# A change to a kernel

A Trainium2 kernel in raw Bass. Each change is traced through the code before it is run; then its result is given, and at the end why.

## The inputs

From the reference program:

~~~python
D_MODEL = 1024
BATCH = 1
SEQ = 256
DEPTH = 2
CHUNK = 64
LEFT_CHUNKS = 8
BAND = (LEFT_CHUNKS + 1) * CHUNK
HEAD_DIM = 64
N_HEADS_A = 8
N_HEADS_C = 8
WIDTH_A = N_HEADS_A * HEAD_DIM
WIDTH_C = N_HEADS_C * HEAD_DIM
POOL_WINDOWS = (2, 4, 8, 16)
N_POOL_GROUPS = 4
POOL_GROUP_DIM = 128
WIDTH_B = N_POOL_GROUPS * POOL_GROUP_DIM
REL_CLIP = 128
N_REL = 2 * REL_CLIP + 1
N_BRANCHES = 3
D_FF = 2816
Q_BLOCK = 128
N_MOD = 9
EPS = 1e-6
NEG_INF = -1e30
SPLIT_SIZES = (WIDTH_A, WIDTH_A, WIDTH_A, WIDTH_B, WIDTH_C, WIDTH_C, WIDTH_C, N_HEADS_C, N_BRANCHES * D_MODEL)
D_IN = sum(SPLIT_SIZES)
SPLIT_POINTS = tuple(int(p) for p in np.cumsum(SPLIT_SIZES)[:-1])
HEADS_PER_GROUP = 8
DILATION_GROUPS = ((128, 1), (512, 4), (2048, 16))
N_GROUPS = len(DILATION_GROUPS)
N_ATTN_HEADS = N_GROUPS * HEADS_PER_GROUP
QKV_WIDTH = N_ATTN_HEADS * HEAD_DIM
ATTN_OUT = HEADS_PER_GROUP * HEAD_DIM
CONV_WIDTH = D_MODEL
CONV_K = 3
NUM_BUCKETS = 32
MAX_DISTANCE = 2048
BLOCK = 128
def setup_inputs(seed=0):
    out = dict(first_inputs(seed))
    for name, value in second_inputs(seed + 1).items():
        if name != "x":
            out[name + "_2"] = value
    return out
def setup_inputs(seed=0):
    import zlib
    import numpy as np
    out = dict(_drawn_inputs(seed))
    spreads = {}
    factors = {'qk_gain': 7.405, 'pool_scale': 3.37}
    for name, (base, spread) in spreads.items():
        noise = np.random.default_rng([zlib.crc32(name.encode()), seed]).standard_normal(out[name].shape)
        drawn = base * np.exp(spread * noise) if base else spread * noise
        out[name] = __import__('jax').numpy.asarray(drawn.astype(out[name].dtype))
    for name, factor in factors.items():
        out[name] = (out[name] * factor).astype(out[name].dtype)
    return out
~~~

## The kernel

This version passes the check below. Parts that the changes do not touch are left out, as marked.

~~~python
from contextlib import ExitStack
import numpy as np
import concourse.bass as bass
from concourse import mybir
F32 = mybir.dt.float32
F32R = mybir.dt.float32r
ALU = mybir.AluOpType
ACT = mybir.ActivationFunctionType
AX_X = mybir.AxisListType.X
P = 128
D = 1024
S = 256
# ... lines 13 to 24 left out
STAGES = [("f", ("a", "b")[layer // 2], "f")[sub] for layer in range(4) for sub in range(3)]
# ... lines 26 to 30 left out
def ffn_units():
    gate, up, down, n = [], [], [], 0
    for i, parts in enumerate(PARTS):
        gate.append(n)
        up.append(n + parts)
        n += 2 * parts
# ... lines 37 to 47 left out
G_A, WA, WC, WO_A = 20, 28, 30, 32
# ... lines 49 to 61 left out
WCONV, G_B, WATTN, WO_B = 22, 38, 42, 44
# ... lines 63 to 67 left out
HEADS = {"a": 16, "b": 8}
TURNS = {"a": 1, "b": 3}
TURN_STEP, VALUE_STEP = {"a": 2, "b": 1}, {"a": 3, "b": 2}
HALVES_AT = {"f": ((4, 7), (10, 12), (15, 17), (20, 22), (24, 26), (28, 30)),
# ... lines 72 to 77 left out
SPLIT = {"f": (0, 1, 2, 3, 4, 5), "a": (1, 2, 3), "b": (0, 1, 2, 3, 4, 5)}
# ... lines 79 to 81 left out
    def __init__(self, sem, per, start=0):
        self.sem, self.start = sem, start
        self.base = [start + sum(per[k] for k in STAGES[:s]) for s in range(len(STAGES) + 1)]
    def at(self, s, k):
        return self.base[s] + k
def build(nc, t, out):
    ctx = ExitStack()
    with ctx:
        def sb(name, shape, dt=F32):
            return ctx.enter_context(nc.sbuf_tensor(name, shape, dt))
        def ps(name, shape):
            return ctx.enter_context(nc.psum_tensor(name, shape, F32))
        def signal(name, f=0, a=0, b=0, start=0):
            return Signal(ctx.enter_context(nc.semaphore(name)), {"f": f, "a": a, "b": b}, start)
        proj_at = -(-nc.sbuf_base // 32) * 32
        proj = sb("proj", [P, 32, S])
        w_extra = nc.alloc_sbuf_tensor_at("w_extra", [P, 2, 2, 2048], F32R, offset=proj_at)
# ... lines 99 to 104 left out
        first_w = nc.alloc_sbuf_tensor_at("first_w", [P, 4, 8, 512], F32, offset=w_both_at)
        ada_sum = sb("ada_sum", [P, 512])
        y_at = -(-nc.sbuf_base // 32) * 32
        y = sb("y", [P, 8, 2, S], F32R)
        probs_odd = nc.alloc_sbuf_tensor_at("probs_odd", [P, 1152], F32, offset=y_at + 4 * 2 * S * 4)
        logits_odd = nc.alloc_sbuf_tensor_at("logits_odd", [P, 768], F32, offset=y_at + (4 * 2 * S + 1152) * 4)
# ... lines 111 to 113 left out
        tok = sb("tok", [P, TT, 1536])
        temp = sb("temp", [P, 1152])
        probs_t = sb("probs_t", [P, 1152])
        bias_at = -(-nc.sbuf_base // 32) * 32
# ... lines 118 to 123 stand in the diff
        c_act = sb("c_act", [P, 2, 8])
        squares = sb("squares", [P, TT, 2])
        norms = sb("norms", [P, 3, TT])
        var, root, rstd = norms[:, 0, :], norms[:, 1, :], norms[:, 2, :]
        ones_r = sb("ones_r", [P, 1], F32R)
# ... lines 129 to 132 left out
        cum_both = nc.alloc_sbuf_tensor_at("cum_both", [P, S], F32R, offset=bias_at + 4 * S)
# ... lines 134 to 158 left out
        def h_count(s, tt, half, merged=0):
# ... lines 160 to 186 left out
        def logit_places(kind, m):
            if kind == "b":
                return (ada_sum[:, 0:384], logits_odd[:, :]) if m % 2 else (temp[:, 0:384], temp[:, 384:1152])
# ... lines 190 to 194 left out
            return (probs_odd if m % 2 else probs_t)[:, :]
        turned = [acc[:, 1536:1920], stat[:, 0:384]]
        def ada_pieces(s, p):
            place = ada_in_y if STAGES[s] == "a" or (STAGES[s] == "b" and p >= 4) else ada_in_bias
# ... lines 199 to 206 stand in the diff
            if STAGES[s] == "a" and p == 5:
                return bank[2][:, :]
            at = 512 * {"a": (0, 0, 1, 2, 3), "b": (0, 1, 2, 0, 1, 3)}[STAGES[s]][p]
            return acc[:, at:at + 512]
# ... lines 211 to 214 left out
        for s, kind in enumerate(STAGES):
# ... lines 216 to 229 left out
        acc_done = signal("acc_done", 3, 12, 9)
        seed_landed = signal("seed_landed", 6 * 16, 6 * 16, 6 * 16)
        ada_part = signal("ada_part", 6 * 8, 6 * 8, 6 * 8)
# ... lines 233 to 238 stand in the diff
        squares_ready = signal("squares_ready", 4, 4, 4)
        var_ready = signal("var_ready", 2, 2, 2)
        root_ready = signal("root_ready", 2, 2, 2)
# ... lines 242 to 282 left out
        heads = {"a": 16, "b": 8}
# ... lines 284 to 301 left out
        first_landed = [[signal(f"first_landed{q}_{part}") for part in range(2)] for q in range(4)]
# ... lines 303 to 320 left out
        table_rows = bass.AP(tensor=table_store.tensor, offset=P - 1,
                             ap=[[P * TAB, 40], [TAB - 1, P], [1, S]])
        table_groups = [bass.AP(tensor=table_store.tensor, offset=P - 1 + (20 * half + 8) * P * TAB,
                                ap=[[P * TAB, 4], [TAB - 1, P], [4 * P * TAB, 3], [1, S]]) for half in range(2)]
        tables = nc.dram_tensor("tables", (40, TAB), F32, kind="Internal").ap()
        block = ctx.enter_context(nc.Block())
# ... lines 327 to 368 left out
        def ada_pairs(s):
            layer = s // 3
            own = [("gate", layer, (3 * (s % 3) + 2) * D + 512 * j) for j in range(2)]
            if s == 11:
                return own
            after, sub = (s + 1) // 3, (s + 1) % 3
            return (own + [("shift", after, 3 * sub * D + 512 * j) for j in range(2)]
                    + [("scale", after, (3 * sub + 1) * D + 512 * j) for j in range(2)])
        items, item_of = [], {}
        for s, kind in enumerate(STAGES):
            for k in range(UNITS[kind]):
                items.append(("unit", s, k, 0))
                items.extend(("half", s, p, part) for p in range(len(ada_pairs(s))) for part in range(2)
                             if HALVES_AT[kind][p][part] == k)
# ... lines 383 to 391 left out
        @block.sync
        def _(sp):
# ... lines 394 to 401 left out
            def load(m):
                what, s, k, part = items[m]
                wait_free(m)
                if what == "unit":
                    src, split = unit_source(s, k)
                else:
                    name, layer, c0 = ada_pairs(s)[k]
                    src, split = ada_cols[layer][:, 4 * part:4 * part + 4, c0:c0 + 512], 4
# ... lines 410 to 416 left out
                sp.dma_start(raw[:, m % RAW, :].rearrange("p (k n) -> p k n", k=split), src
# ... lines 418 to 436 left out
            for m, (what, s, k, part) in enumerate(items):
# ... lines 438 to 441 left out
                if what == "unit" and s in TABLES_IN and k in (12, 15, 18, 21, 24):
# ... lines 443 to 445 left out
                    sp.dma_start(table_store[first_table:first_table + 4],
                                 tables[first_table:first_table + 4].unsqueeze(1).to_broadcast([4, P, TAB])
# ... lines 448 to 452 left out
        @block.scalar
        def _(act):
            activate = nc.scalar.activation
            def high(s, k):
# ... lines 457 to 461 left out
                src, landed, count = raw_of("unit", s, k, 0)
                act.wait_ge(landed, count)
                if unit_before[n] is not None:
                    act.wait_ge(used.sem, unit_before[n] + 1)
                elif s and k < 2 and STAGES[s - 1] == "f":
                    wait_used(s - 1, 1)
                elif s and k < 2:
# ... lines 469 to 471 left out
                elif k >= 2:
                    act.wait_ge(first_done.sem, 2 if k < 4 else 4)
                activate(halves_of[n][0], src, ACT.Copy).then_inc(high_ready.sem, 1)
                for p in splits_behind(s, k):
                    if STAGES[s] == "b" and p == 4:
# ... lines 477 to 483 stand in the diff
                p = ADA_AT[STAGES[s]].get(k)
                if p is None or p >= len(ada_pairs(s)) or ada_pairs(s)[p][0] == "scale":
                    return
                dst = gate_all if ada_pairs(s)[p][0] == "gate" else shift_all
                act.wait_ge(ada_used.sem, ada_used.at(s, p + 1))
                activate(dst[:, 512 * (p % 2):512 * (p % 2) + 512], ada_bank(s, p), ACT.Copy
                         ).then_inc(mod_ready.sem, 1)
            def square(s, tt, half):
# ... lines 492 to 495 left out
                activate(half_of(work, tt, half), half_of(x, tt, half), ACT.Square,
                         accum_out=squares[:, tt, half:half + 1]).then_inc(squares_ready.sem, 1)
            def norm(s, tt):
# ... lines 499 to 502 left out
                activate(root[:, tt:tt + 1], squares[:, tt, 1:2], ACT.Sqrt, scale=1.0 / D,
                         bias=var[:, tt:tt + 1]).then_inc(root_ready.sem, 1)
            def high_of_h(s, tt, half, merged=0):
                act.wait_ge(h_turned.sem, h_turned.at(s, h_count(s, tt, half, merged)))
                activate(h_high[:, 4 * half:4 * half + 4, tokens(tt)], fours(turn_bank(s, tt, half)), ACT.Copy
# ... lines 508 to 513 left out
            def root_table():
                act.wait_ge(zeros_ready.sem, 2)
                activate(eps[:, 1:2], eps[:, 0:1], ACT.Sqrt)
# ... lines 517 to 527 left out
            def ffn(s):
                def silu(n, tt):
                    if tt == 0:
                        act.wait_ge(part_done.sem, part_done.at(s, gate_count(n)))
                    elif n == SIDE:
# ... lines 533 to 537 left out
                    activate(silu_at(tt, BLOCKS[n]), bank[tt][:, 0:BLOCKS[n]], ACT.Silu).then_inc(silu_ready.sem, 1)
                def high_of_hidden(n, tt):
# ... lines 540 to 544 left out
                    activate(y_high[:, first:first + c // P, tokens(tt)], fours(bank[2 + tt][:, 0:c]), ACT.Copy
# ... lines 546 to 577 left out
            def evacuate(s, j, tt, table, dst, func=ACT.Copy):
                activate(dst, bank[(BANK_A if STAGES[s] == "a" else BANK_B)[j] + tt][:, :], func
# ... lines 580 to 589 left out
            def exps(s, i):
                for half, logits in enumerate(logit_places(STAGES[s], i)):
                    c = 2 * (i % 2) + half
                    act.wait_ge(logits_ready.sem, logits_ready.at(s, 2 * i + half + 1))
                    activate(logits, logits, ACT.Exp, bias=neg_top[:, c:c + 1], accum_out=total[:, c:c + 1]
# ... lines 595 to 597 left out
            def sigmoid(s, k):
                g = proj_f[:, 4096 + 2048 * k:6144 + 2048 * k]
                act.wait_ge(taken.sem, taken.at(s + 1, 0))
                activate(g, g, ACT.Sigmoid).then_inc(gates_ready.sem, 1)
            def attention(s, copy_gate, gates_from):
                kind = STAGES[s]
                wide, turns, count = {"a": P, "b": 3 * P}[kind], TURNS[kind], HEADS[kind]
                def out_pair(tile):
                    act.wait_ge(out_done.sem, out_done.at(s, tile + 1))
                    activate(y_high[:, tile, :], small[:, S:2 * S], ACT.Copy).then_inc(y_high_ready.sem, 1)
                for i in range(count + TURN_STEP[kind] + 1):
                    pair_at = i - VALUE_STEP[kind] - 1
                    if pair_at >= 0 and pair_at % 2 == 0:
                        out_pair(pair_at // 2)
                    m = i - TURN_STEP[kind]
                    if 0 <= m < count:
                        for part in range(turns):
                            n = turns * m + part
                            w = 3 * wide // turns
                            act.wait_ge(turned_done.sem, turned_done.at(s, n + 1))
                            activate(turned_place(kind, m)[:, w * part:w * part + w], turned[n % 2][:, 0:w], ACT.Copy
                                     ).then_inc(turned_ready.sem, 1)
                    if i < count and (kind, i) != ("b", 0):
                        exps(s, i)
                    if (kind, i) == ("a", count + 1):
                        sigmoid(s, 0)
                    if i % 4 == 3 and i < count:
                        copy_gate(i // 4, 0)
                    if i % 2 == 0 and 0 < i <= count:
                        if i % 4 == 0:
                            copy_gate(i // 4 - 1, 1)
                        high(s, gates_from + i // 2 - 1 + 4)
# ... lines 630 to 637 left out
            def mixer_a(s):
# ... lines 639 to 683 left out
                for k in range(4, G_A):
# ... lines 685 to 704 left out
                    if k == 11:
                        act.wait_ge(side_landed.sem, side_landed.at(s, 48))
                        activate(f_high, f_raw, ACT.Copy).then_inc(f_split.sem, 1)
# ... lines 708 to 716 left out
                    if k == 14:
                        act.wait_ge(f_abs_ready.sem, f_abs_ready.at(s, 1))
                        activate(f_abs, f_abs, ACT.Exp, scale=-1.0).then_inc(step_act.sem, 1)
                        act.wait_ge(step_act.sem, step_act.at(s, 1))
                        activate(f_abs, f_abs, ACT.Ln, bias=1.0).then_inc(step_act.sem, 1)
                    if k == 18:
                        act.wait_ge(cum_done.sem, cum_done.at(s, 2))
                        activate(cum_both[0:104, :], acc[0:104, 0:S], ACT.Copy, scale=-1.0).then_inc(cum_high.sem, 1)
# ... lines 725 to 727 left out
                attention(s, copy_gate, G_A)
# ... lines 729 to 732 left out
            def mixer_b(s):
# ... lines 734 to 755 left out
                for k in range(4, G_B):
# ... lines 757 to 759 left out
                    if 10 <= k < 18 and k % 2 == 0:
# ... lines 761 to 764 left out
                        activate(temp[:, 0:512], bank[(k - 10) % 4][:, :], ACT.Copy).then_inc(copied_c.sem, 1)
                    if 18 <= k < 22:
                        i = k - 18
                        act.wait_ge(conv_times.sem, conv_times.at(s, i + 1))
                        activate(y_high[:, 2 * i:2 * i + 2, :], pairs(temp[:, 512:1024]), ACT.Copy
# ... lines 770 to 772 left out
                    if 26 <= k:
# ... lines 774 to 777 left out
                        activate(flat(proj[:, 2 * i:2 * i + 2, :]), bank[i % 4][:, :], ACT.Copy,
# ... lines 779 to 784 left out
                attention(s, copy_gate, G_B)
# ... lines 786 to 803 left out
            activate(flat(c_act[:, :, :]), params[:, CVEC:CVEC + 16], ACT.Silu).then_inc(c_ready.sem, 1)
            for i in range(4):
                g = params[:, QKG + 2 * i:QKG + 2 * i + 1]
                activate(g, g, ACT.Copy, scale=HEAD ** -0.5).then_inc(c_ready.sem, 1)
            def shift_out(half):
                act.wait_ge(first_done.sem, 2 * half + 1)
                activate(shift_all[:, 512 * half:512 * half + 512], first_acc(2 * half), ACT.Copy
# ... lines 811 to 837 left out
        @block.gpsimd
        def _(pool):
            pool.memset(eps[:, :], EPS).then_inc(zeros_ready.sem, 1)
            pool.memset(seed[:, :], 0.0).then_inc(zeros_ready.sem, 1)
        @block.vector
        def _(dve):
# ... lines 844 to 850 left out
            def low(s, k, with_sums=True):
                if k >= UNITS[STAGES[s]]:
                    s, k = s + 1, k - UNITS[STAGES[s]]
                if s > 11:
                    return
                n = first_unit[s] + k
# ... lines 857 to 866 stand in the diff
                for p in range(len(ada_pairs(s))):
                    for part in range(2):
                        if HALVES_AT[STAGES[s]][p][part] == k and (STAGES[s], p) != ("a", 5):
                            for tile in range(4):
# ... lines 871 to 873 left out
            def sum_step(s, p, k):
                name, layer, c0 = ada_pairs(s)[p]
                src, landed, count = raw_of("half", s, p, k // 4)
                if k % 4 == 0:
                    dve.wait_ge(landed, count)
                if k == 0:
                    dve.wait_ge(seed_landed.sem, seed_landed.at(s, 16 * (p + 1)))
                    if p == 0 or p - 1 not in SPLIT[STAGES[s]]:
                        dve.wait_ge(ada_used.sem, ada_used.at(s, p))
                    else:
                        dve.wait_ge(ada_split.sem, ada_split.at(s, split_number(s, p - 1)))
                else:
                    dve.wait_ge(ada_part.sem, ada_part.at(s, 8 * p + k))
                fused(out=ada_sum[:, :], in0=src[:, 512 * (k % 4):512 * (k % 4) + 512], scalar=c_act[:, layer // 2, k:k + 1],
                      in1=ada_sum[:, :] if k else seed[:, :], op0=ALU.mult, op1=ALU.add).then_inc(ada_part.sem, 1)
            def scale_ready(s, k):
                p = ADA_AT[STAGES[s]].get(k)
                if p is None or p >= len(ada_pairs(s)) or ada_pairs(s)[p][0] != "scale":
# ... lines 892 to 895 left out
                fused(out=g, in0=ada_bank(s, p), scalar=1.0, in1=g, op0=ALU.add, op1=ALU.mult
# ... lines 897 to 902 left out
            def update(s, tt, half):
# ... lines 904 to 910 left out
                tensor(xx, xx, w, ALU.add).then_inc(x_ready.sem, 1)
            def spread(s, tt):
                dve.wait_ge(squares_ready.sem, squares_ready.at(s, 2 * tt + 1))
                nc.vector.tensor_scalar(var[:, tt:tt + 1], squares[:, tt, 0:1], 1.0 / D, EPS, ALU.mult, ALU.add
# ... lines 915 to 917 left out
            def normed_half(s, tt, half):
# ... lines 919 to 924 left out
                else:
                    linked(scaled)
                    tensor(w, w, shift_all[:, c], ALU.add).then_inc(normed.sem, 1)
# ... lines 928 to 935 left out
            def low_of_h(s, tt, half, merged=0):
                dve.wait_ge(h_high_ready.sem, h_high_ready.at(s, h_count(s, tt, half, merged)))
                dst = slice(4 * half, 4 * half + 4)
                tensor(h_low[:, dst, tokens(tt)], fours(turn_bank(s, tt, half)),
                       h_high[:, dst, tokens(tt)].bitcast(F32), ALU.subtract).then_inc(h_ready.sem, 1)
# ... lines 941 to 958 left out
            def early(s, between=None):
                if s < 11:
                    low(s + 1, 0)
                if between:
                    between()
# ... lines 964 to 966 left out
            def ffn(s):
                def product(n, tt):
# ... lines 969 to 972 left out
                    elif tt == 0:
# ... lines 974 to 978 left out
                def low_of_hidden(n, tt):
# ... lines 980 to 982 left out
                    tensor(y_low[:, dst, tokens(tt)], fours(bank[2 + tt][:, 0:c]),
                           y_high[:, dst, tokens(tt)].bitcast(F32), ALU.subtract).then_inc(hidden_split.sem, 1)
# ... lines 985 to 1020 left out
            def attention(s, gates_from):
                kind = STAGES[s]
                groups, ago, count, values = {"a": 1, "b": GROUPS2}[kind], TURN_STEP[kind], HEADS[kind], VALUE_STEP[kind]
# ... lines 1024 to 1070 left out
                def heads():
# ... lines 1072 to 1091 left out
            def merge(s, tt, half, group, last_unit, gates, first=False, last=False):
# ... lines 1093 to 1101 left out
                add = tensor(w, w, part, ALU.add)
                if last:
                    add.then_inc(normed.sem, 1)
            def mixer_a(s):
                l = (s // 3) % 2
                def heads_in(i):
                    j = QK_A[i]
                    for tt in range(TT):
                        dve.wait_ge(head_squared.sem, head_squared.at(s, 2 * i + tt + 1))
                        nc.vector.tensor_reduce(head_sq[:, tt, :],
                                                temp[:, 512 * tt:512 * tt + 512].rearrange("p (h e) -> p h e", e=HEAD),
                                                AX_X, ALU.add).then_inc(head_summed.sem, 1)
# ... lines 1114 to 1120 left out
                begin_heads, heads = attention(s, G_A)
# ... lines 1122 to 1125 left out
                for k in range(4, G_A):
# ... lines 1127 to 1170 left out
                    if k == 12:
                        dve.wait_ge(f_split.sem, f_split.at(s, 1))
                        tensor(f_low, f_raw, f_high.bitcast(F32), ALU.subtract).then_inc(f_split.sem, 1)
# ... lines 1174 to 1202 left out
            def mixer_b(s):
                l = (s // 3) % 2
                def conv(i):
# ... lines 1206 to 1226 left out
                    tensor(y_low[:, 2 * i:2 * i + 2, :], pairs(temp[:, 512:1024]),
                           y_high[:, 2 * i:2 * i + 2, :].bitcast(F32), ALU.subtract).then_inc(conv_split.sem, 1)
# ... lines 1229 to 1232 left out
                begin_heads, heads = attention(s, G_B)
# ... lines 1234 to 1267 left out
            def first_sum(q, tiles):
                w, to = first_w[:, q], tiles[0]
                for k in tiles:
# ... lines 1271 to 1274 left out
                    else:
                        dve.wait_ge(first_part.sem, first_steps[0])
                        ins = fused(out=w[:, to, :], in0=w[:, k, :], scalar=c_act[:, 0, k:k + 1], in1=w[:, to, :],
                                    op0=ALU.mult, op1=ALU.add)
# ... lines 1279 to 1281 left out
            nc.vector.tensor_copy(ones_r[:, :], const[:, ONES:ONES + 1]).then_inc(ones_ready.sem, 1)
            linked(tensor(pick_sum, ident[:, 0:8], ident[:, 32:40], ALU.add))
            linked(tensor(pick_sum, pick_sum, ident[:, 64:72], ALU.add))
            tensor(pick[:, :], pick_sum, ident[:, 96:104], ALU.add).then_inc(pick_ready.sem, 1)
# ... lines 1286 to 1288 left out
            nc.vector.tensor_copy(probs_t[:, 0:1024].rearrange("p (k n) -> p k n", k=8),
                                  c_act[:, 0, :].unsqueeze(2).to_broadcast([P, 8, P])).then_inc(c_spread.sem, 1)
            def first_scale(half):
                dve.wait_ge(first_done.sem, 2 * half + 2)
                g = scale_all[:, 512 * half:512 * half + 512]
                fused(out=g, in0=first_acc(2 * half + 1), scalar=1.0, in1=g, op0=ALU.add, op1=ALU.mult
# ... lines 1295 to 1309 left out
            nc.vector.tensor_copy(tok_f[0:16, 0:P - 1], tok_f[0:16, P - 1:P].to_broadcast([16, P - 1])
                                  ).then_inc(table_ready.sem, 1)
            dve.wait_ge(params_turned.sem, 2)
            tensor(tok_f[0:24, 4 * TAB:5 * TAB], bank[3][0:24, 0:TAB], tok_f[0:24, 3 * TAB:4 * TAB], ALU.add
# ... lines 1314 to 1330 left out
        @block.tensor
        def _(pe):
            mm = nc.tensor.matmul
            def triple(dst, a_h, a_l, b_h, b_l, start):
                mm(dst, a_h, b_h, start=start, stop=False, skip_group_check=True)
                mm(dst, a_h, b_l, start=False, stop=False, skip_group_check=True)
                return mm(dst, a_l, b_h, start=False, stop=True, skip_group_check=True)
            def weights(s, k, split):
                n = first_unit[s] + k
                pe.wait_ge(low_ready.sem, n + 1)
                return [w.rearrange("p (k n) -> p k n", k=split) for w in halves_of[n]]
            def block_unit(s, k, tt, dst, part=0, parts=2, fresh=False, first=0, end=None):
                split = 8 // parts
                wh, wl = weights(s, k, split)
                for kk in range(first, end or split):
                    tile = split * part + kk
# ... lines 1347 to 1350 left out
                if end:
# ... lines 1352 to 1354 left out
                elif part == parts - 1:
                    last.then_inc(part_done.sem, 1)
            def channel_unit(s, k, dst, first=0, end=8):
                wh, wl = weights(s, k, 8)
                for tile in range(first, end):
# ... lines 1360 to 1363 left out
                if end == 8:
# ... lines 1365 to 1388 left out
            def ada(s, k):
                p = ADA_AT[STAGES[s]].get(k)
                if p is None or p >= len(ada_pairs(s)):
                    return
                split = p in SPLIT[STAGES[s]]
                if split:
                    pe.wait_ge(ones_ready.sem, 1)
                    pe.wait_ge(ada_split.sem, ada_split.at(s, split_number(s, p)))
                else:
                    pe.wait_ge(ada_part.sem, ada_part.at(s, 8 * (p + 1)))
                pe.wait_ge(mod_ready.sem, mod_ready.at(s, p))
                if STAGES[s] == "f":
                    block_now = max(n for n in range(LAST + 1) if GATE[n] < k)
                    if block_now == SIDE:
# ... lines 1403 to 1409 stand in the diff
                              skip_group_check=True)
                else:
                    last = mm(ada_bank(s, p), ones, ada_sum[:, :], start=True, stop=True, skip_group_check=True)
                last.then_inc(ada_used.sem, 1)
            def mod_wait(s, p):
                pe.wait_ge(mod_ready.sem, mod_ready.at(s, min(p, len(ada_pairs(s)))))
            def first_direct(q, tiles):
                for k in tiles:
                    pe.wait_ge(first_landed[q][k // 4].sem, 16)
                    mm(first_acc(q), probs_t[:, P * k:P * k + P], first_w[:, q, k, :], start=False, stop=False,
                       skip_group_check=True)
            def first_summed(q, steps):
                pe.wait_ge(first_part.sem, steps)
                mm(first_acc(q), ones, first_w[:, q, 4 if q in (1, 2) else 0, :], start=False, stop=True, skip_group_check=True
                   ).then_inc(first_done.sem, 1)
            def ffn(s):
# ... lines 1426 to 1435 left out
                def up(n, tt, part, first=0, end=None):
# ... lines 1437 to 1441 left out
                    else:
                        block_unit(s, k, tt, bank[2 + tt][:, :], part, 2, False, first, end)
# ... lines 1444 to 1522 left out
            def attention(s, gate_unit, between):
                kind = STAGES[s]
                groups, turns, count, ago = {"a": 1, "b": GROUPS2}[kind], TURNS[kind], HEADS[kind], VALUE_STEP[kind]
                wide = P * groups
                def score(m, half):
# ... lines 1528 to 1533 left out
                    return mm(dst[:, 0:w], proj[rows_, qt + h_no // 2, P * half:P * half + P],
                              proj[rows_, kt + h_no // 2, 0:w], start=True, stop=not forget, skip_group_check=True)
                def group_score(m, half, g):
# ... lines 1537 to 1539 left out
                    return mm(dst, proj[first:first + HEAD, 4 * g + m // 2, P * half:P * half + P],
                              proj[first:first + HEAD, 12 + 4 * g + m // 2, 0:w], start=True, stop=True,
                              skip_group_check=True)
# ... lines 1543 to 1549 left out
                def forget_score(m, half):
                    at = slice(HEAD * (m % 2), HEAD * (m % 2) + 40)
                    w = P * (1 + half)
                    return mm(score_places(kind, m)[half][:, 0:w], pick[at, m - 8:m - 7].to_broadcast([40, P]),
                              cum_both[at, 0:w], start=False, stop=True, skip_group_check=True)
                def scores(m):
# ... lines 1556 to 1563 left out
                        pe.wait_ge(logits_ready.sem, logits_ready.at(s, 2 * m))
                    for half in range(2):
                        last = [score(m, half), score(m + 1, half)]
                        if m >= 8:
# ... lines 1568 to 1578 stand in the diff
                        if n >= 2:
                            pe.wait_ge(turned_ready.sem, turned_ready.at(s, n - 1))
                        for j, g3 in enumerate((part,) if kind == "b" else (0, 1, 2)):
                            for g in range(groups):
                                c = P * g if g3 == 0 else S * g + P * (g3 - 1)
                                d = wide * j + P * g
                                last = nc.tensor.transpose(turned[n % 2][:, d:d + P],
                                                           (both if g3 else first_half)[:, c:c + P], ident)
                        last.then_inc(turned_done.sem, 1)
                def values(m):
                    if m:
                        pe.wait_ge(y_ready.sem, y_ready.at(s, m // 2))
                    pe.wait_ge(turned_ready.sem, turned_ready.at(s, turns * (m + 2)))
                    base = 1024 if m >= 8 else 0
                    for half in range(2):
                        parts = [(0, 0)] if half == 0 else [(0, 1), (1, 2)]
                        todo = [(g, kt, g3) for kt, g3 in parts for g in range(groups)]
                        for j, (g, kt, g3) in enumerate(todo):
                            for head in (m, m + 1):
# ... lines 1598 to 1600 left out
                                last = mm(small[r0:r0 + HEAD, S + P * half:S + P * half + P], tok[:, kt, c:c + HEAD],
                                          turned_place(kind, head)[:, p0:p0 + P], start=j == 0,
                                          stop=j == len(todo) - 1, skip_group_check=True)
                    last.then_inc(out_done.sem, 1)
# ... lines 1605 to 1623 stand in the diff
                            values(i - ago)
                return scores, heads
            def last_rows(s, first):
                turn_h(s, 0, 1, 4)
# ... lines 1628 to 1638 left out
            def mixer_a(s):
                def block(j, part, tt, fresh=False, first_row=0, end=None):
                    if part == 0 and j in (6, 7, 8, 9):
                        pe.wait_ge(qk_ready.sem, qk_ready.at(s, 2 * (j - 6) + tt + 1))
                    elif part == 0 and j >= 2:
                        before = {2: 0, 3: 1, 4: 2}.get(j, j - 1)
                        pe.wait_ge(taken.sem, taken.at(s, TAKEN_A.index((before, tt)) + 1))
                    block_unit(s, 2 * j + part, tt, bank[BANK_A[j] + tt][:, :], part, 2, fresh, first_row, end)
# ... lines 1647 to 1655 left out
                block(0, 0, 0, True)
                block(0, 1, 0, True)
                block(1, 0, 0)
                block(1, 1, 0, False, 0, 2)
                turn_h(s, 1, 0)
                block(1, 1, 0, False, 2, 3)
                turn_h(s, 1, 1)
                block(1, 1, 0, False, 3)
                block(0, 0, 1, True)
                block(0, 1, 1, True)
                block(1, 0, 1)
                block(1, 1, 1)
                for k in range(4, G_A):
# ... lines 1669 to 1671 left out
                    for tt in range(TT):
# ... lines 1673 to 1675 left out
                        else:
                            block(k // 2, k % 2, tt)
                    if k == 5:
# ... lines 1679 to 1681 left out
                        for g in range(4):
                            mm(acc[:, 512 * g:512 * g + S], tok[:, 0, 512 + P * g:512 + P * g + P],
                               proj_f[:, 384 * g:384 * g + S], start=True, stop=False, skip_group_check=True)
                            last = mm(acc[:, 512 * g + P:512 * g + S], tok[:, 1, 512 + P * g:512 + P * g + P],
                                      proj_f[:, 384 * g + S:384 * g + S + P], start=False, stop=True,
                                      skip_group_check=True)
                        last.then_inc(pool_d_done.sem, 1)
                    if k == 6:
                        for g in range(4):
                            pe.wait_ge(pool_d_ready.sem, pool_d_ready.at(s, g + 1))
                            last = mm(acc[:, 512 * g + S:512 * g + 2 * S], proj_f[:, 1536 + P * g:1536 + P * g + P],
                                      proj[:, 8 + g, :], start=True, stop=True, skip_group_check=True)
# ... lines 1694 to 1712 left out
                    if k == 18:
                        pe.wait_ge(logf_ready.sem, logf_ready.at(s, 1))
                        mm(acc[:, S + 32:S + 40], upto[:, 0:P], logf[:, 0, 0:8], start=True, stop=True,
                           skip_group_check=True)
                        mm(acc[:, S + 40:S + 48], upto[:, P:S], logf[:, 0, 0:8], start=True, stop=False,
                           skip_group_check=True)
                        mm(acc[:, S + 40:S + 48], upto[:, 0:P], logf[:, 1, 0:8], start=False, stop=True,
                           skip_group_check=True).then_inc(cum_done.sem, 1)
                        mm(acc[0:104, 0:S], logf[:, 0, 0:104], upto, start=True, stop=False, skip_group_check=True)
                        mm(acc[0:104, P:S], logf[:, 1, 0:104], upto[:, 0:P], start=False, stop=True,
                           skip_group_check=True).then_inc(cum_done.sem, 1)
# ... lines 1724 to 1728 left out
                def between(i):
# ... lines 1730 to 1742 left out
                scores, heads = attention(s, lambda q, part, tt: block(10 + q, part, tt), between)
                scores(0)
                heads()
# ... lines 1746 to 1752 left out
                                turn_h(s, 0, 0, 4)
                            row_unit(s, WC + i, tt, y, (4 + 2 * i, 5 + 2 * i), start=i == 0, last=i == 1,
                                     taken_before=4 if i == 0 else None, halves=(half,))
                mod_wait(s, 6)
# ... lines 1757 to 1763 stand in the diff
                    block_unit(s, first + part, tt, bank[BANK_B[j] + tt][:, :], part, 2, fresh, first_row, end)
                block(0, 0, 0, True)
                block(0, 1, 0, True)
                block(1, 0, 0)
                block(1, 1, 0, False, 0, 2)
                turn_h(s, 1, 0)
                block(1, 1, 0, False, 2, 3)
                turn_h(s, 1, 1)
                block(1, 1, 0, False, 3)
                block(0, 0, 1, True)
                block(0, 1, 1, True)
                block(1, 0, 1)
                block(1, 1, 1)
                for k in range(4, G_B):
                    if k < 10:
                        for tt in range(TT):
                            block(k // 2, k % 2, tt)
                    elif WCONV <= k < WCONV + 4:
# ... lines 1782 to 1787 left out
                    else:
# ... lines 1789 to 1792 left out
                        elif j < 12 and j % 2 == 0:
                            pe.wait_ge(copied_c.sem, copied_c.at(s, (j - 4) // 2 + 1))
                        elif j < 12:
                            pe.wait_ge(conv_in.sem, conv_in.at(s, (j - 4) // 2 + 1))
                        elif j < 16:
# ... lines 1798 to 1807 left out
                def between(i):
                    if i == HEADS["b"]:
                        pe.wait_ge(logits_ready.sem, logits_ready.at(s, 16))
                        pe.wait_ge(y_ready.sem, y_ready.at(s, 2))
# ... lines 1812 to 1818 stand in the diff
                scores(0)
                channel_unit(s, G_B - 1, bank[3], 5)
                mod_wait(s, 6)
                heads()
# ... lines 1823 to 1834 left out
            mm(bank[3][0:24, 0:TAB], tok_f[0:32, TAB:TAB + 24], tok_f[0:32, 2 * TAB:3 * TAB], start=True, stop=True
# ... lines 1836 to 1838 left out
            def first_seeds(q):
                mm(first_acc(q), ones[0:1, :], first_bias[q], start=True, stop=False, skip_group_check=True)
# ... lines 1841 to 1875 left out
def kernel(**inputs):
# ... lines 1877 to 1879 left out
    row = lambda *parts: np.concatenate([np.ascontiguousarray(p).reshape(-1, P) for p in parts])
# ... lines 1881 to 1902 left out
    for c0 in (2 * QKV2 // 3, QKV2 + 2 * QKV2 // 3):
        heads = arrays["w_in_2"][:, :, c0:c0 + QKV2 // 3]
        heads[:] = heads.reshape(*heads.shape[:2], 4, 2, HEAD)[:, :, :, ::-1].reshape(heads.shape)
# ... lines 1906 to 1911 left out
~~~

## The check

Each version is built for the chip and then run in the instruction-level simulator with its race detector on. The run must end, and the outputs must be finite and agree with the reference within bounds. A version can fail by a data race, a semaphore race, a deadlock, NaN or inf, wrong values, a read of memory that it has not written, or a refusal by the build. The simulator fills memory that was never written with NaN and refuses most reads of bytes that still belong to an earlier tile.

## Change 1, to the kernel above

~~~diff
--- before.py
+++ after.py
@@ -118,6 +118,8 @@
         bias_t = sb("bias_t", [P, 2, 768])
         ada_in_bias = nc.alloc_sbuf_tensor_at("ada_in_bias", [P, 2, 512], F32R, offset=bias_at)
         ada_in_y = nc.alloc_sbuf_tensor_at("ada_in_y", [P, 2, 512], F32R, offset=y_at + 4 * 2 * S * 4)
+        moved_in_bias = nc.alloc_sbuf_tensor_at("moved_in_bias", [P, 512], F32, offset=bias_at + 4 * 512)
+        moved_in_y = nc.alloc_sbuf_tensor_at("moved_in_y", [P, 512], F32, offset=y_at + 4 * 2 * S * 4 + 4 * 512)
         const = sb("const", [P, CONSTS])
         params = sb("params", [P, PARAMS])
         seed = sb("seed", [P, 512])
@@ -199,8 +201,14 @@
             return place[:, 0, :], place[:, 1, :]
         def split_number(s, p):
             return SPLIT[STAGES[s]].index(p) + 1
-        def splits_behind(s, k):
-            return [p for p in SPLIT[STAGES[s]] if p < len(ada_pairs(s)) and HALVES_AT[STAGES[s]][p][1] + 1 == k]
+        def folded(s):
+            return STAGES[s] in ("f", "b")
+        def fold_places(s, p):
+            whole = ada_pieces(s, p)[0]
+            moved = moved_in_y if STAGES[s] == "b" and p >= 4 else moved_in_bias
+            return whole[0:64, :], whole[64:P, :], whole, moved[0:64, :]
+        def splits_behind(s, k, units=1):
+            return [p for p in SPLIT[STAGES[s]] if p < len(ada_pairs(s)) and HALVES_AT[STAGES[s]][p][1] + units == k]
         def ada_bank(s, p):
             if STAGES[s] == "f":
                 return bank[1][:, :]
@@ -233,6 +241,8 @@
         ada_used = signal("ada_used", 6, 6, 6)
         ada_high_ready = signal("ada_high_ready", 6, 3, 6)
         ada_split = signal("ada_split", 6, 3, 6)
+        ada_moved = signal("ada_moved", 6, 3, 6)
+        ada_folded = signal("ada_folded", 6, 3, 6)
         mod_ready = signal("mod_ready", 6, 6, 6, 2)
         gain_landed = signal("gain_landed", 16, 16, 16, 16)
         x_ready = signal("x_ready", 4, 4, 4)
@@ -477,7 +487,14 @@
                         wait_used(s, WCONV + 3)
                     act.wait_ge(ada_used.sem, ada_used.at(s, p))
                     act.wait_ge(ada_part.sem, ada_part.at(s, 8 * p + 8))
-                    activate(ada_pieces(s, p)[0], ada_sum[:, :], ACT.Copy).then_inc(ada_high_ready.sem, 1)
+                    if folded(s):
+                        activate(fold_places(s, p)[3], ada_sum[64:P, :], ACT.Copy).then_inc(ada_moved.sem, 1)
+                    else:
+                        activate(ada_pieces(s, p)[0], ada_sum[:, :], ACT.Copy).then_inc(ada_high_ready.sem, 1)
+                if folded(s):
+                    for p in splits_behind(s, k, 2):
+                        act.wait_ge(ada_folded.sem, ada_folded.at(s, split_number(s, p)))
+                        activate(fold_places(s, p)[0], ada_sum[0:64, :], ACT.Copy).then_inc(ada_high_ready.sem, 1)
             def wait_used(s, k):
                 act.wait_ge(used.sem, used.at(s, k + 1))
             def modulate(s, k):
@@ -857,10 +874,20 @@
                 dve.wait_ge(high_ready.sem, n + 1)
                 tensor(halves_of[n][1], raw_of("unit", s, k, 0)[0], halves_of[n][0].bitcast(F32), ALU.subtract
                        ).then_inc(low_ready.sem, 1)
-                for p in splits_behind(s, k):
-                    high_part, low_part = ada_pieces(s, p)
-                    dve.wait_ge(ada_high_ready.sem, ada_high_ready.at(s, split_number(s, p)))
-                    tensor(low_part, ada_sum[:, :], high_part.bitcast(F32), ALU.subtract).then_inc(ada_split.sem, 1)
+                if folded(s):
+                    for p in splits_behind(s, k):
+                        dve.wait_ge(ada_moved.sem, ada_moved.at(s, split_number(s, p)))
+                        tensor(ada_sum[0:64, :], ada_sum[0:64, :], fold_places(s, p)[3], ALU.add
+                               ).then_inc(ada_folded.sem, 1)
+                    for p in splits_behind(s, k, 2):
+                        high_part, low_part, _, _ = fold_places(s, p)
+                        dve.wait_ge(ada_high_ready.sem, ada_high_ready.at(s, split_number(s, p)))
+                        tensor(low_part, ada_sum[0:64, :], high_part.bitcast(F32), ALU.subtract).then_inc(ada_split.sem, 1)
+                else:
+                    for p in splits_behind(s, k):
+                        high_part, low_part = ada_pieces(s, p)
+                        dve.wait_ge(ada_high_ready.sem, ada_high_ready.at(s, split_number(s, p)))
+                        tensor(low_part, ada_sum[:, :], high_part.bitcast(F32), ALU.subtract).then_inc(ada_split.sem, 1)
                 if with_sums:
                     sums(s, k)
             def sums(s, k):
@@ -1403,7 +1430,10 @@
                         pe.wait_ge(hidden_ready.sem, hidden_ready.at(s, 2 * block_now + 2))
                     else:
                         pe.wait_ge(silu_ready.sem, silu_ready.at(s, 2 * block_now + 2))
-                if split:
+                if split and folded(s):
+                    last = mm(ada_bank(s, p), ones_r[:, 0:1].to_broadcast([P, P]), fold_places(s, p)[2], start=True,
+                              stop=True, skip_group_check=True)
+                elif split:
                     high_part, low_part = ada_pieces(s, p)
                     mm(ada_bank(s, p), ones_r[:, 0:1].to_broadcast([P, P]), high_part, start=True, stop=False, skip_group_check=True)
                     last = mm(ada_bank(s, p), ones_r[:, 0:1].to_broadcast([P, P]), low_part, start=False, stop=True,
@@ -1568,11 +1598,11 @@
                             last = [forget_score(m, half), forget_score(m + 1, half)]
                         last[0].then_inc(scores_done.sem, 1)
                         last[1].then_inc(scores_done.sem, 1)
-                def turn(m):
+                def turn(m, parts):
                     if (kind, m) == ("b", 0):
                         pe.wait_ge(qk_ready.sem, qk_ready.at(s, 12))
                     first_half, both = logit_places(kind, m)
-                    for part in range(turns):
+                    for part in parts:
                         n = turns * m + part
                         if part < 2:
                             pe.wait_ge(probs_ready.sem, probs_ready.at(s, 2 * m + (part + 1 if kind == "b" else 2)))
@@ -1605,19 +1635,24 @@
                 def heads():
                     for i in range(count + ago):
                         if kind == "a" and 2 <= i < count + 2:
-                            turn(i - 2)
+                            turn(i - 2, (0,))
                         if (kind, i) == ("b", 4):
                             pe.wait_ge(qk_ready.sem, qk_ready.at(s, 12))
                         if 0 < i < count:
                             scores(i)
                         if kind == "b" and i == count:
                             between(i)
-                        if kind == "b" and 1 <= i <= count:
-                            turn(i - 1)
+                        if kind == "b" and 1 <= i < count:
+                            turn(i - 1, (0, 1))
+                            gate_unit(i // 4, i // 2 % 2, i % 2, 0, 1)
+                            turn(i - 1, (2,))
+                            gate_unit(i // 4, i // 2 % 2, i % 2, 1)
+                        elif i < count:
+                            gate_unit(i // 4, i // 2 % 2, i % 2)
                         if kind == "b" and i == count:
+                            turn(i - 1, (0, 1))
                             between(i + 1)
-                        if i < count:
-                            gate_unit(i // 4, i // 2 % 2, i % 2)
+                            turn(i - 1, (2,))
                         if kind == "a":
                             between(i)
                         if i >= ago and (i - ago) % 2 == 0:
@@ -1757,7 +1792,7 @@
                 last_rows(s, WO_A)
             def mixer_b(s):
                 def block(j, part, tt, fresh=False, first_row=0, end=None):
-                    if part == 0 and j in (2, 3, 4, 6):
+                    if part == 0 and first_row == 0 and j in (2, 3, 4, 6):
                         before = {2: 0, 3: 1, 4: 2, 6: 5}[j]
                         pe.wait_ge(taken.sem, taken.at(s, TAKEN_B.index((before, tt)) + 1))
                     first = 2 * j if j < 5 else G_B + 2 * (j - 5)
@@ -1812,7 +1847,7 @@
                         rows(0, 0)
                     else:
                         rows(0, 1, (0,))
-                scores, heads = attention(s, lambda q, part, tt: block(5 + q, part, tt), between)
+                scores, heads = attention(s, lambda q, part, tt, first_row=0, end=None: block(5 + q, part, tt, False, first_row, end), between)
                 channel_unit(s, G_B - 1, bank[3], 0, 5)
                 pe.wait_ge(qk_ready.sem, qk_ready.at(s, 11))
                 mod_wait(s, 5)
~~~

### Trace

1. Hunks in order.
 - `moved_in_bias` and `moved_in_y`: [P,512] F32 aliases, 2048 bytes past the start of `ada_in_bias` and `ada_in_y`.
 - `folded`, `fold_places`, and a `units` argument on `splits_behind`.
 - Semaphores `ada_moved` and `ada_folded`, each declared `6, 3, 6`.
 - ACT `high`: a copy of `ada_sum[64:P]` to `moved[0:64]`, and one unit later a copy of `ada_sum[0:64]` to the high piece.
 - DVE `low`: the fold add, and one unit later the low piece.
 - PE `ada`: one matmul on the whole piece in place of two.
 - `turn(m, parts)`, and `heads` interleaving turn parts with gate unit parts.
 - mixer_b's `block` waits on `taken` only at `first_row == 0`, and its lambda passes the row bounds on.

2. Aliases. `ada_in_bias` is [P,2,512] of 4-byte elements, so `place[:, 1, :]` starts at byte 2048. `moved_in_bias` at `bias_at + 4 * 512` is exactly that second half, and `moved_in_y` likewise. No space is added, and both stay within the range that the two old pieces covered.

3. Operands. The ACT copy reads partitions 64..127 and writes 0..63, all SBUF. The DVE add has both SBUF inputs at partition 0. The low subtract reads `ada_sum[0:64]` and `high_part` at partition 0 and writes partitions 64..127. The Trainium skill's hang condition for VectorE concerns two SBUF inputs that start in different quadrants; both inputs start in quadrant 0 here, so it does not arise.

4. Arithmetic. After the fold, row r < 64 holds sum[r] + sum[r+64]. The whole piece holds high in 0..63 and low in 64..127. Ones over K=128 gives the sum of high plus low, equal to the old two-pass result apart from rounding. This is the intended value.

5. Does the next sum overwrite `ada_sum` too soon? In stage "f", p=0 ends at unit 7, so the move is at k=8 and high and low are at k=9; p=1 starts at 10. For p=3 the end is 22, low comes at k=24, and p=4 starts at 24: `low` issues the split before `sums(s, k)`, and `sum_step` at k==0 waits on `ada_split.at(s, split_number(s, p - 1))`. The last one ends at 30, hence k=32. The unit count is in omitted lines; 2816 columns in units of 2048 values per partition give 11+11+11=33 units, so 32 exists.

6. Handshake within one stage. ACT at k=8 waits on `ada_used` and `ada_part`, then increments `ada_moved`. DVE `low(8)` waits on `ada_moved`, adds, and increments `ada_folded`. ACT at k=9 waits on `ada_folded`, copies high, and increments `ada_high_ready`. DVE `low(9)` waits on that and increments `ada_split`. There is no cycle if the counts are right.

7. Counts. `signal(name, f=0, a=0, b=0, start=0)` makes `signal("ada_moved", 6, 3, 6)` mean f=6, a=3, b=6, and `base` is `start + sum(per[k] for k in STAGES[:s])`. Who increments it in stage "a"? Both new increments stand under `if folded(s):`, and `folded` is `STAGES[s] in ("f", "b")`. In "a" ACT takes the `else` and increments only `ada_high_ready`; DVE takes the `else` and increments only `ada_split`. These names are new in the change, so no omitted line of the old kernel can supply the three missing counts.

8. By hand. `STAGES` begins f, a, f.
 - Stage 0: `ada_pairs(0)` has 6 entries and SPLIT["f"] has 6, so `ada_moved` and `ada_folded` go 1..6 and waits `at(0,1..6)` = 1..6 are met.
 - Stage 1 is "a": base 6, neither semaphore waited on nor incremented, both stay at 6.
 - Stage 2 is "f": base = 6 + 3 = 9.
   - ACT at k=8 increments `ada_moved` to 7.
   - DVE `low(2, 8)` waits on `ada_moved.at(2, 1)` = 10, sees 7, and stops.
   - ACT at k=9 waits on `ada_folded.at(2, 1)` = 10 with the value 6, and stops.

9. Could ACT bring `ada_moved` to 10 first? It would need the moves for p=1, 2 and 3 at k=13, 18 and 23. Each is in a later `high` call on the same in-order ACT stream, behind the k=9 wait. Each also needs `ada_part` from DVE, which is stopped. `ada_folded` is incremented only by DVE behind its own wait. No path releases either engine.

10. Do the old counters stay right? `ada_high_ready` and `ada_split` are incremented in "a" through the else branches, three times for SPLIT["a"] = (1, 2, 3), and six times in "f" and "b" before the last stage. They match `6, 3, 6`; only the two new ones carry three increments that nobody makes.

11. PE attention for "b". For 1 <= i < 8 `turn(i-1, (0, 1))`, half a gate block, `turn(i-1, (2,))`, then the rest. The n numbers `turns * m + part` keep their order, so the waits on `turned_ready.at(s, n - 1)` and the ACT order n agree. At i=8, parts 0 and 1 come before `between(9)` and part 2 after it. At i=0 the `elif i < count` runs the full gate unit.

12. Gate pieces. `first_row=0, end=1` then `first_row=1, end=None` cover rows 0..split-1 once each. Accumulation flags and the `if end:` branch are in omitted lines. The removed repeat of the `taken` wait for `first_row == 1` is covered by the first piece on the same PE stream. For kind "a", `turn(i - 2, (0,))` equals the old range(1), and its gate unit falls to the `elif`.

13. Weighing. HALVES_AT for "b", ADA_AT and parts of `block_unit` are not printed, so their timing stays open, but they matter only in stages or paths other than the first stop. The count fault is met on every schedule, in stage 2 at the first fold: DVE waits for 10 on a semaphore at 7 and ACT waits for 10 on one at 6. The forecast is a deadlock there, before any output is complete.

Verdict before the run: it deadlocks (chance of passing: 2 in 100).

### Result

The version deadlocked.

~~~text
DeadlockException: Deadlock detected!
simulate(): machine quiescent with 12 timeline(s) still parked — deadlock:
  Core 0: ACT waits for DVE, DVE waits for ACT.
  Core 0: ACT is stuck at I-2095 (Activation, kernel.py:497): ada_folded (Sem115) is 6 and must be >= 10. DVE I-5933 (TensorTensor, kernel.py:880) would add 1, but DVE is stuck at it; 49 more instructions would add to it.
  Core 0: DVE is stuck at I-5933 (TensorTensor, kernel.py:880): ada_moved (Sem114) is 7 and must be >= 10. ACT I-2122 (Activation, kernel.py:491) would add 1, but comes 17 instructions after I-2095, where ACT is stuck; 48 more instructions would add to it.
  Core 0: PL is stuck at I-24973 (EventSemaphore, just after kernel.py:858): barrier_Pool_Activation_PE_DVE_SP_gather (Sem96) is 0 and must be >= 4. ACT I-24964 (Drain, just after kernel.py:520) would add 1, but 
~~~

## Trying a fix

Steps 7 and 8 found this fault. The message's ada_folded at 6 and ada_moved at 7, both awaited at 10, are stage 2's base of 6 + 3 plus one. Stage "a" makes none of the three declared increments, so both declarations must give it 0.

~~~diff
--- before.py
+++ after.py
@@ -242,6 +242,6 @@
         ada_high_ready = signal("ada_high_ready", 6, 3, 6)
         ada_split = signal("ada_split", 6, 3, 6)
-        ada_moved = signal("ada_moved", 6, 3, 6)
-        ada_folded = signal("ada_folded", 6, 3, 6)
+        ada_moved = signal("ada_moved", 6, 0, 6)
+        ada_folded = signal("ada_folded", 6, 0, 6)
         mod_ready = signal("mod_ready", 6, 6, 6, 2)
         gain_landed = signal("gain_landed", 16, 16, 16, 16)
~~~

With 0 for stage "a", the base of stage 2 is 6, so its first waits ask for 7, which the first move and the first fold supply. Stages "f" and "b" make six of each, and the last stage needs only two. The open risk is what the deadlock hid: the fold's timing in stage "b", where the left-out HALVES_AT and ADA_AT decide, the reuse of the aliased pieces, and the gate blocks cut in rows. Chance of passing: 77 in 100.

The patched version passed the check.

The run confirms that two corrected budgets suffice in the simulator; the patched version was not run on a chip. The patch cures the fault: waits in stages after an "a" stage now ask for counts that ACT and DVE reach. It gives up no overlap and no part of the change. Three increments of each semaphore in every "a" stage would also match the old budgets, but nothing there would wait on them. No run tested any other hunk alone.

## Why change 1 failed

The rule comes from the code: `self.base` adds a stage's budget whether or not the stage makes the increments, so the budgets of the stages before a wait must add up to the increments that those stages make. The last stage may declare six and make two, since no base behind it is waited on. The neighbouring `6, 3, 6` semaphores are safe because each kind of stage before the last increments them as often as declared. A chip would hang as well, since the Trainium skill names unsatisfiable semaphore waits as a usual cause of hangs.

The trace in hindsight. Steps 7 and 8 decided it, and step 9 rightly closed the escape through later moves. One phrase in step 11 is false: the piece between the turns is not half a gate block. `gate_unit(i // 4, i // 2 % 2, i % 2, 0, 1)` runs one of the four rows of a `block_unit` call with `parts=2`, as `range(first, end or split)` shows, and the other three follow `turn(i - 1, (2,))`. The slip does not touch the verdict. The unit count of 33 in step 5 rested on omitted lines, and step 13 left the timing of "b" open, as `HALVES_AT` for "b", `ADA_AT` and parts of `block_unit` are not printed. The failing run stops in stage 2, before any "b" stage; the patched version keeps all of this unchanged and passed, which settles it for the simulator only.

To carry over. When a change adds a semaphore whose wait values come from per-stage budgets, count the increments in each kind of stage and compare them with the declaration, above all for a kind that takes the other branch. Test the first wait after that stage.
